# A change to a kernel

A Trainium2 kernel in Tile. Each change is traced through the code before it is run; then its result is given, and at the end why.

## The inputs

From the reference program:

~~~python
D_MODEL = 1024
BATCH = 1
SEQ = 256
DEPTH = 1
PLE_DIM = 256
D_FF = 2816
N_HEADS = 8
N_KV_HEADS = 2
HEAD_DIM = 64
HEADS_PER_GROUP = N_HEADS // N_KV_HEADS
NSA_WIDTH = N_HEADS * HEAD_DIM
KV_WIDTH = N_KV_HEADS * HEAD_DIM
S5_WIDTH = D_MODEL - NSA_WIDTH
S5_GROUP = 16
S5_GROUPS = S5_WIDTH // S5_GROUP
S5_STATE = 64
CMP_LEN = 32
CMP_STRIDE = 16
CMP_HIDDEN = 256
SEL_BLOCK = 64
SEL_TOPK = 16
WINDOW = 512
Q_BLOCK = 128
ROPE_THETA = 10000.0
RMS_EPS = 1e-6
NEG = -1e30
BIG = 1e9
IN_COLS = NSA_WIDTH + 6 * KV_WIDTH + 3 * N_HEADS + S5_WIDTH
DEPTH_2 = 2
CTX_LEN = 256
GRID_W = 64
N_BRANCH = 3
BRANCH_W = D_MODEL // 2
RET_HEADS = 4
RET_DK = BRANCH_W // RET_HEADS
DIFF_HEADS = 4
DIFF_DV = BRANCH_W // DIFF_HEADS
DIFF_DQK = DIFF_DV // 2
MLP_GROUPS = 4
MLP_GW = BRANCH_W // MLP_GROUPS
CHUNK = 128
RET_CHUNK = 128
ROPE_BASE = 10000.0
EPS = 1e-6
KV_SIZES = (BRANCH_W, BRANCH_W, BRANCH_W, BRANCH_W)
REST_SIZES = (BRANCH_W,) * 7 + (N_BRANCH * D_MODEL,)
def setup_inputs(seed=0):
    out = dict(first_inputs(seed))
    for name, value in second_inputs(seed + 1).items():
        if name != "x":
            out[name + "_2"] = value
    return out
def setup_inputs(seed=0):
    import zlib
    import numpy as np
    out = dict(_drawn_inputs(seed))
    spreads = {}
    factors = {'norm_mix': 3.14,
     'cmp_pe_k': 8.0,
     'cmp_pe_v': 2.784,
     's5_a_re': 8.0,
     's5_a_im': 2.718,
     's5_log_dt': 2.754,
     's5_b_re': 3.87,
     's5_b_im': 3.838,
     's5_c_re': 3.842,
     's5_c_im': 3.794,
     's5_b_glu': 8.0,
     'norm_ffn2': 2.827,
     'norm_ple': 6.127,
     'g_post_2': 2.675,
     'diff_lambda_q_2': 4.123,
     'diff_lambda_k_2': 8.0}
    for name, (base, spread) in spreads.items():
        noise = np.random.default_rng([zlib.crc32(name.encode()), seed]).standard_normal(out[name].shape)
        drawn = base * np.exp(spread * noise) if base else spread * noise
        out[name] = jnp.asarray(drawn.astype(out[name].dtype))
    for name, factor in factors.items():
        out[name] = (out[name] * factor).astype(out[name].dtype)
    return out
~~~

## The kernel

This version passes the check below. Parts that the changes do not touch are left out, as marked.

~~~python
import contextlib
import math
import numpy as np
import concourse.bacc as bacc
import concourse.bass as bass
import concourse.tile as tile
from concourse import mybir
from concourse.bass_utils import run_bass_kernel_spmd
F32 = mybir.dt.float32
F32R = mybir.dt.float32r
AF = mybir.ActivationFunctionType
ALU = mybir.AluOpType
AX = mybir.AxisListType
T = 256
D = 1024
# ... lines 16 to 34 left out
def _cst_layout():
# ... lines 36 to 41 left out
    )):
# ... lines 43 to 46 left out
        sizes.append(o)
# ... lines 48 to 107 left out
def _layout(i):
# ... lines 109 to 132 left out
    a["cb"] = np.broadcast_to(np.stack([i["c_2"][0], i["c_ctx_2"]])[None], (128, 2, D))
# ... lines 134 to 142 left out
    kc, vc, ks, vs, kw, vw = (w[:, 512 + 128 * n:640 + 128 * n] for n in range(6))
    g = w[:, 1280:1304].reshape(D, 8, 3).transpose(0, 2, 1).reshape(D, 24)
    u = w[:, 1304:1816]
    a["w_inB"] = _wb(np.concatenate([u, q, kc, ks, kw, vc], 1))
# ... lines 147 to 172 left out
    rk, rv, dk, dv, rq, rg, dq, dg, mu, mv, mg = s
    ml = w[:, :, 5632:8704]
    for l in range(2):
        a[f"wB{l}"] = _wb(np.concatenate([x[l] for x in (rk, rq, dk, dq, mu, mg)], 1))
        for nm, x in (("rk", rk), ("rv", rv), ("dv", dv), ("mv", mv), ("rg", rg), ("dg", dg)):
# ... lines 178 to 202 left out
BOFF = {"rk": 0, "rq": 4, "dk": 8, "dq": 12, "mu": 16, "mg": 20}
class Kern:
    def __init__(self, tc, nc, a, out):
        self.tc, self.nc, self.a, self.out = tc, nc, a, out
    def run(self):
        tc, nc = self.tc, self.nc
        with (
            tc.tile_pool(name="cst", bufs=1) as cst,
            tc.tile_pool(name="wr", bufs=3) as self.wr,
            tc.tile_pool(name="wh", bufs=3) as self.wh,
            tc.tile_pool(name="wl", bufs=3) as self.wl,
            tc.tile_pool(name="res", bufs=1) as self.res,
            tc.tile_pool(name="pair", bufs=1) as self.pairs,
            tc.tile_pool(name="nrm", bufs=2) as self.nrm,
            tc.tile_pool(name="cper", bufs=1) as self.cper,
            tc.tile_pool(name="dram", bufs=1, space=bass.MemoryType.DRAM) as dram,
            tc.tile_pool(name="mm", bufs=2, space=PSUM) as self.mm,
            tc.tile_pool(name="sm", bufs=2, space=PSUM) as self.sm,
            tc.tile_pool(name="ps2", bufs=2, space=PSUM) as self.ps2,
        ):
# ... lines 223 to 250 left out
            self.nrx = nrx.enter_context(tc.tile_pool(name="nrx", bufs=2, side="right"))
            with tc.tile_pool(name="s5c", bufs=1) as s5c:
                with tc.tile_pool(name="fe1", bufs=2, side="right") as fe:
# ... lines 254 to 256 left out
                ca = contextlib.ExitStack()
                self.ca = ca.enter_context(tc.tile_pool(name="ca", bufs=1, side="right"))
# ... lines 259 to 261 left out
            ca.close()
            self.every, self.half = EV_F2, H_F2
            with tc.tile_pool(name="kvp", bufs=1) as self.kvp:
                with tc.tile_pool(name="plep", bufs=1, side="right") as plep:
# ... lines 266 to 290 left out
    def split(self, src, shape, pools=None):
        nc = self.nc
        wr, wh, wl = pools or (self.wr, self.wh, self.wl)
# ... lines 294 to 298 left out
        if self.wrx and (self.nsplit % 4 == 1 if self.wx1 else self.nsplit % 5 in WX):
            wr = wh = wl = self.wrx
            xb = 1 if self.wx1 else None
        raw = wr.tile([128, 1024], F32, tag="raw", name="raw", bufs=xb)
        hi = wh.tile([128, 1024], F32R, tag="hi", name="hi", bufs=xb)
        lo = wl.tile([128, 1024], F32R, tag="lo", name="lo", bufs=xb)
        nc.sync.dma_start(raw[:, :n].rearrange(pat, **kw), src)
        nc.scalar.copy(hi[:, :n], raw[:, :n])
# ... lines 307 to 309 left out
        if cut:
            nc.gpsimd.tensor_tensor(lo[:, n - cut:n], raw[:, n - cut:n], hi[:, n - cut:n].bitcast(F32), op=ALU.subtract)
        eng.tensor_tensor(lo[:, :n - cut], raw[:, :n - cut], hi[:, :n - cut].bitcast(F32), op=ALU.subtract)
# ... lines 313 to 316 left out
        nc.tensor.matmul(ps, lh, rh, start=start, stop=False)
        nc.tensor.matmul(ps, lh, rl, start=False, stop=False)
        nc.tensor.matmul(ps, ll, rh, start=False, stop=stop)
    def tile_b(self, ps, w, pair, k0=0, first=True, last=True):
        wh, wl = w
# ... lines 322 to 326 left out
    def proj_b(self, w_ap, m0, pair, evac, alt=False):
        nk = w_ap.shape[2]
        for i in range(2):
            if alt:
                ps = self.sd("mmb").rearrange("p (a b) -> p a b", a=2)
            else:
                ps = self.mm.tile([128, 2, T], F32, tag="mm", name="mmb")
            for e in range(2):
                w = self.split(w_ap[m0 + 2 * i + e], (nk, 128))
                self.tile_b(ps[:, e, :], w, pair)
            evac(i, ps)
    def proj_a(self, w_ap, n, pair, kstep):
        ps = [self.mm.tile([128, 2, T], F32, tag="mm", name="mma").rearrange("p a b -> p (a b)") for _ in range(2)]
        xh, xl = pair
        for k0 in range(0, 8, kstep):
            kk = min(kstep, 8 - k0)
            wh, wl = self.split(w_ap[:, k0:k0 + kk, :], (kk, n))
            for t in range(2):
                for k in range(kk):
                    s = slice(t * 128, t * 128 + 128)
# ... lines 347 to 351 left out
    def new_pair(self, n, tag, pool=None):
        pool, bufs = (pool, 1) if pool and tag != "yg" else (pool or self.pairs, 1)
        return (pool.tile([128, n, T], F32R, tag=tag + "h", name=tag + "h", bufs=bufs),
                pool.tile([128, n, T], F32R, tag=tag + "l", name=tag + "l", bufs=bufs))
    def pair_from(self, pair, k, src):
        nc = self.nc
        nc.scalar.copy(pair[0][:, k, :], src)
        nc.vector.tensor_tensor(pair[1][:, k, :], src, pair[0][:, k, :].bitcast(F32), op=ALU.subtract)
    def gained(self, h, g, tag):
        nc = self.nc
        pair = self.new_pair(8, tag)
# ... lines 363 to 367 left out
    def sumsq(self, tiles, call=False, scale=None, acc=None, pre=False, first=False):
# ... lines 369 to 386 left out
        V = self.nc.vector
# ... lines 388 to 393 left out
        ps = self.sm.tile([128, 512], F32, tag="sm", name="bs")[:, :T]
        self.nc.tensor.matmul(ps, self.c("ones"), acc, start=True, stop=True)
        return ps
    def rstd(self, acc, site, eps=1e-6):
        nc = self.nc
        r = self.nrm.tile([128, T], F32, tag="rstd", name="rstd")
        if site in RT:
# ... lines 401 to 405 left out
            (nc.scalar.copy if RC else nc.vector.tensor_copy)(r, ps)
# ... lines 407 to 424 left out
    def scaled(self, h, g, r, tag, p):
        nc = self.nc
        pair = self.new_pair(8, tag)
# ... lines 428 to 434 left out
    def ffn(self, h, n, gain, l, fe, s5c=None, plep=None, rstd=None):
        nc = self.nc
        V = nc.vector
# ... lines 438 to 443 left out
        with self.tc.tile_pool(name="ffn" + n, bufs=2) as p, self.tc.tile_pool(name="fps" + n, bufs=2, space=PSUM) as fps:
            self.bg = [self.wmod(l, p, (1, 0) if l else (1,))]
            gp = {}
            def up(m):
# ... lines 448 to 463 left out
                nc.scalar.copy(gh, t)
# ... lines 465 to 487 left out
            def mid():
# ... lines 489 to 496 left out
                self.cpair1 = self.modulated(self.stream(self.ctx1), self.mods[1], 1, "A")
                for n in range(2):
                    nc.sync.dma_start(self.spill[n], self.cpair1[n].bitcast(F32))
# ... lines 500 to 506 left out
    def rope(self, p, ps, n, dst, cos, sin, half):
# ... lines 508 to 510 left out
        for a in range(128 // half):
            b = a ^ 1
            nc.scalar.copy(rot[b * half:(b + 1) * half], ps[a * half:(a + 1) * half, :n, :])
# ... lines 514 to 516 left out
    def mixer(self, h):
        with self.tc.tile_pool(name="mix", bufs=1) as p:
            return self.mixer_in(h, p)
    def mixer_in(self, h, p):
# ... lines 521 to 528 left out
        pair = self.gained(h, "mix", "A")
# ... lines 530 to 539 left out
        rp = tc.tile_pool(name="rope", bufs=2)
# ... lines 541 to 547 left out
        wB = self.a["w_inB"]
        def ev_u(i, ps):
            nc.vector.tensor_tensor(uT[:, 2 * i:2 * i + 2, :], ps, rb2, op=ALU.mult)
        self.proj_b(wB, 0, pair, ev_u, 0 in MA)
        def ev_q(i, ps):
            self.rope(rp_, ps, 2, qT[:, 2 * i:2 * i + 2, :], cosr, sinr, 32)
        self.proj_b(wB, 4, pair, ev_q, 1 in MA)
        def ev_k(i, ps):
            if i == 0:
                self.rope(rp_, ps, 2, kk[:, 0:2, :], cosr, sinr, 32)
            else:
                self.rope(rp_, ps, 1, kk[:, 2:3, :], cosr, sinr, 32)
                nc.vector.tensor_tensor(kk[:, 3, :], ps[:, 1, :], rstd, op=ALU.mult)
        self.proj_b(wB, 8, pair, ev_k, 2 in MA)
# ... lines 562 to 567 left out
        opair = self.new_pair(8, "A")
        with (
            tc.tile_pool(name="s5", bufs=2) as sp,
            tc.tile_pool(name="nsa", bufs=2) as np_,
            tc.tile_pool(name="s5p", bufs=1, space=PSUM) as self.s5p,
# ... lines 573 to 576 left out
        with tc.tile_pool(name="glu", bufs=2) as gp:
# ... lines 578 to 593 left out
    def s5_setup(self, sp, tp):
        nc, tc = self.nc, self.tc
        C = lambda nm: sp.tile([128, 16], F32, name="s5" + nm, tag="s5" + nm, bufs=1)
        V = nc.vector
# ... lines 598 to 603 left out
        are, aim = self.v("are"), self.v("aim")
# ... lines 605 to 650 left out
        for hf in range(2):
            hs = slice(8 * hf, 8 * hf + 8)
            bb = lambda z: z[:, hs, None].to_broadcast([128, 8, 32])
            tmp = tp.tile([128, T], F32, tag="t", name="ctmp").rearrange("p (a b) -> p a b", a=8)
            G.tensor_tensor(cr[:, hs, :], craws[0][:, hs, :], bb(br), op=ALU.mult)
            G.tensor_tensor(tmp, craws[1][:, hs, :], bb(bi), op=ALU.mult)
            G.tensor_tensor(cr[:, hs, :], cr[:, hs, :], tmp, op=ALU.subtract)
            tmp = tp.tile([128, T], F32, tag="t", name="ctmp").rearrange("p (a b) -> p a b", a=8)
            G.tensor_tensor(ci[:, hs, :], craws[0][:, hs, :], bb(bi), op=ALU.mult)
            G.tensor_tensor(tmp, craws[1][:, hs, :], bb(br), op=ALU.mult)
            G.tensor_tensor(ci[:, hs, :], ci[:, hs, :], tmp, op=ALU.add)
        nc.vector.tensor_scalar(ci, ci, -1.0, None, op0=ALU.mult)
        self.s5t = f, r, braw, cr, ci
    def s5(self, sp, uT):
        nc = self.nc
        V, G = nc.vector, nc.gpsimd
        tt = lambda o, x, y, op: V.tensor_tensor(o, x, y, op=op)
        f, r, braw, cr, ci = self.s5t
        for j in range(4):
            psy = self.s5p.tile([128, 512], F32, name="psy")[:, :T]
            for qq in range(4):
# ... lines 672 to 688 left out
                pb = self.s5p.tile([128, 512], F32, name="pbu").rearrange("p (a b) -> p a b", a=2)
                for ri in range(2):
                    nc.tensor.matmul(pb[:, ri, :], braw[q0:q0 + 32, j, ri, :], uT[q0:q0 + 32, j, :],
                                     start=True, stop=True, tile_position=(q0, 0))
                tt(t1, pb[:, 0, :], co, ALU.mult)
                tt(t2, pb[:, 1, :], si, ALU.mult)
                tt(t3, pb[:, 1, :], co, ALU.mult)
                tt(t4, pb[:, 0, :], si, ALU.mult)
# ... lines 697 to 700 left out
                V.tensor_tensor_scan(zr, rb, t1, 0.0, ALU.mult, ALU.add)
                V.tensor_tensor_scan(zi, rb, t3, 0.0, ALU.mult, ALU.add)
                u1, u2, u3, u4 = W("u1"), W("u2"), W("u3"), W("u4")
                tt(u1, zr, co, ALU.mult)
                tt(u2, zi, si, ALU.mult)
                tt(u3, zr, si, ALU.mult)
                tt(u4, zi, co, ALU.mult)
                G.tensor_tensor(u1, u1, u2, op=ALU.subtract)
                G.tensor_tensor(u3, u3, u4, op=ALU.add)
                nc.tensor.matmul(psy[q0:q0 + 32, :], cr[:, pr, :], u1, start=True, stop=False, tile_position=(0, q0))
                nc.tensor.matmul(psy[q0:q0 + 32, :], ci[:, pr, :], u3, start=False, stop=True, tile_position=(0, q0))
            y = W("y")
            V.scalar_tensor_tensor(y, uT[:, j, :], self.v("s5d", j), psy, op0=ALU.mult, op1=ALU.add)
            w = self.gelu2(lambda nm: W(nm), y, T)
            nc.vector.tensor_scalar(uT[:, j, :], w, 0.5, None, op0=ALU.mult)
    def glu(self, sp, yg, opair):
        nc = self.nc
        V = nc.vector
        ypair = self.new_pair(4, "yg", sp)
        for j in range(4):
            self.pair_from(ypair, j, yg[:, j, :])
        hb = sp.tile([128, 4], F32, name="hb")
        V.tensor_scalar(hb, self.v("bglu"), 0.5, None, op0=ALU.mult)
        def ev(i, ps):
            for e2 in range(2):
                m = 2 * i + e2
                t = sp.tile([128, T], F32, tag="gt", name="gt")
                nc.scalar.activation(t, ps[:, e2, :], AF.Tanh, scale=0.5, bias=hb[:, m:m + 1])
                V.scalar_tensor_tensor(t, t, 1.0, yg[:, m, :], op0=ALU.add, op1=ALU.mult)
                nc.scalar.mul(opair[0][:, 4 + m, :], t, 0.5)
                V.scalar_tensor_tensor(opair[1][:, 4 + m, :], t, 0.5, opair[0][:, 4 + m, :].bitcast(F32),
                                       op0=ALU.mult, op1=ALU.subtract)
# ... lines 733 to 739 stand in the diff
        for g in range(2):
            for rp in range(2):
                for a in range(2):
                    s = slice(64 * g, 64 * g + 64)
                    nc.vector.tensor_tensor(
                        blk[64 * rp:64 * rp + 64, 8 * a:8 * a + 8, g, :].rearrange("p b c -> p c b"),
                        v[s, a:a + 15, :, rp],
                        pe[s, rp, 8 * a:8 * a + 8][:, None, :].to_broadcast([64, 15, 8]), op=ALU.add)
# ... lines 748 to 754 stand in the diff
                nc.tensor.matmul(ps, blk[:, rr, :, :].rearrange("p a b -> p (a b)"), raw[:, r, :],
                                 start=rr == 0, stop=rr == 15)
        w = self.gelu2(lambda nm: p.tile([30, T], F32, tag=nm, name=nm, bufs=1), ps, T)
        pt = self.sm.tile([128, 512], F32, tag="sm", name="cpt")
        for m in range(2):
            nc.tensor.transpose(pt[:, 32 * m:32 * m + 30], w[:, 128 * m:128 * m + 128], self.c("ident")[:30, :30])
            hid_cb(m, pt[:, 32 * m:32 * m + 30])
    def nsa(self, p, qT, kk, vtok, gate, opair):
        nc = self.nc
        V = nc.vector
        ident = self.c("ident")
        wk2 = p.tile([128, 2, 128], F32, name="wk2", bufs=1)
        nc.sync.dma_start(wk2, self.a["wck2"])
        wv2 = p.tile([128, 2, 64], F32, name="wv2", bufs=1)
        nc.sync.dma_start(wv2, self.a["wcv2"])
        hidk = p.tile([128, 2, 30], F32, name="hidk", bufs=1)
        self.compress(p, "k", kk[:, 0, :], lambda m, w: nc.scalar.mul(hidk[:, m, :], w, 0.5))
        psk = self.sm.tile([128, 512], F32, tag="sm", name="psk")[:, :30]
        for m in range(2):
            nc.tensor.matmul(psk, wk2[:, m, :], hidk[:, m, :], start=m == 0, stop=m == 1)
        kcm = p.tile([128, 15], F32, name="kcm", bufs=1)
        nc.scalar.copy(kcm[0:64], psk[0:64, 0:15])
        nc.scalar.copy(kcm[64:128], psk[64:128, 15:30])
        hidv = p.tile([128, 2, T], F32, tag="hidv", name="hidv", bufs=1).rearrange("p m (g a c) -> p m g a c", g=2, a=4)
        nc.gpsimd.memset(hidv, 0.0)
        def cb(m, w):
            for g in range(2):
                nc.scalar.mul(hidv[:, m, g, :, 0:15],
                              w[:, 15 * g:15 * g + 15][:, None, :].to_broadcast([128, 4, 15]), 0.5)
        self.compress(p, "v", kk[:, 3, :], cb)
        psv = self.sm.tile([128, 512], F32, tag="sm", name="psv")[:, :128]
        for g in range(2):
# ... lines 787 to 790 left out
        nc.scalar.copy(vcm, psv)
        psc = []
        for e in range(2):
            pe_ = self.sm.tile([128, 512], F32, tag="sm", name="psc")[:, :128].rearrange("p (t h c) -> p t h c", t=2, h=4)
            psc.append(pe_)
            s = slice(64 * e, 64 * e + 64)
# ... lines 797 to 804 left out
        ca = self.c("cadd").rearrange("p (t c) -> p t c", t=2)[:, :, None, :].to_broadcast([128, 2, 8, 15])
        cm = self.c("cmul").rearrange("p (t c) -> p t c", t=2)[:, :, None, :].to_broadcast([128, 2, 8, 15])
        sb = st[:, :, :, None].to_broadcast([128, 2, 8, 15])
        with (self.tc.high_priority(HPS) if HPS else contextlib.nullcontext()):
            for e in range(2):
                V.tensor_tensor(sc[:, :, 4 * e:4 * e + 4, :], psc[e][:, :, :, 0:15], ca[:, :, 0:4, :], op=ALU.add)
# ... lines 811 to 820 left out
        for t in range(2):
            for hh in range(2):
                nc.tensor.transpose(pst[:, hh * 256 + t * 128:hh * 256 + t * 128 + 128],
                                    pc[:, t, 4 * hh:4 * hh + 4, :].rearrange("p h c -> p (h c)"), ident)
        pcT = p.tile([128, 2, T], F32, name="pcT", bufs=1)
        nc.scalar.copy(pcT, pst.rearrange("p (a b) -> p a b", a=2))
        mask = self.c("mask")
        for i in range(4):
            po = self.sm.tile([128, 512], F32, tag="sm", name="psO").rearrange("p (a b) -> p a b", a=2)
            a = 32 * i
            for t in range(2):
# ... lines 832 to 835 left out
                for e in range(2):
                    s = slice(64 * e, 64 * e + 64)
# ... lines 838 to 855 left out
                for kt in range(t + 1):
# ... lines 857 to 860 left out
                    nc.scalar.copy(pT[:, kt, :, :, :], pt)
                ts_ = slice(128 * t, 128 * t + 128)
# ... lines 863 to 868 left out
            for e in range(2):
                s = slice(64 * e, 64 * e + 64)
                nc.scalar.copy(opair[0][s, i, :], po[s, e, :])
# ... lines 872 to 880 left out
    def ple(self, p, h, pp):
        with self.tc.tile_pool(name="plps", bufs=2, space=PSUM) as pps:
# ... lines 883 to 885 left out
        pair = self.gained(h, "ple", "B")
# ... lines 887 to 902 left out
        V = self.nc.vector
# ... lines 904 to 906 left out
        V.tensor_tensor(self.gfe, g, g, op=ALU.mult)
        self.rsq(self.gfe, self.gfe, 1.0, p=0.5)
        V.tensor_tensor(self.gfm, g, self.mods[0][:, 8:16, 0], op=ALU.mult)
    def final_norm(self, h, mod):
# ... lines 911 to 913 left out
        pair = self.new_pair(8, "B")
# ... lines 915 to 925 left out
    def wmod(self, l, pool, js):
        nc = self.nc
        mod = self.mods[l]
        cb = pool.tile([128, len(js), D], F32, tag="cb", name="cb", bufs=1)
        self.after(cb[:, 0, 0:1])
        j0 = min(js)
        nc.sync.dma_start(cb, self.a["cb"][:, j0:j0 + len(js), :])
        nc.scalar.activation(cb, cb, AF.Silu)
# ... lines 934 to 936 left out
        for m in range(24):
# ... lines 938 to 942 left out
            for j in jj:
                o = w if j == jj[-1] else pool.tile([128, D], F32, tag="mp", name="mp", bufs=1)
                nc.vector.tensor_tensor_reduce(o, w, cb[:, j - j0, :], 1.0, 0.0, ALU.mult, ALU.add, mod[:, m, j:j + 1])
            yield
        js_ = slice(j0, j0 + len(js))
        n = len(js)
        b = self.v("bmod")[:, 24 * l:24 * l + 24]
        V = nc.vector
# ... lines 951 to 955 left out
    def modulated(self, x, mod, which, tag):
        nc = self.nc
        r = self.rstd(self.sumsq([x] * 8, call=True, pre=PQ & 4), 6)
        pair = self.new_pair(8, tag)
        for k in range(8):
            t = self.nrx.tile([128, T], F32, tag="mt", name="mt")
            nc.vector.tensor_tensor(t, x(k), r, op=ALU.mult)
            nc.vector.tensor_scalar(t, t, mod[:, 8 + k, which:which + 1], mod[:, k, which:which + 1],
# ... lines 964 to 973 left out
            t = self.nrx.tile([128, T], F32, tag="cx", name="cx")
# ... lines 975 to 979 left out
    def decays(self):
        nc = self.nc
        V = nc.vector
        C = lambda nm, n=16: self.cper.tile([128, n], F32, name="dec" + nm)
# ... lines 984 to 987 left out
        V.tensor_tensor(e, e, x, op=ALU.min)
        nc.scalar.activation(e, e, AF.Exp)
        V.tensor_scalar(s, e, 2.0, None, op0=ALU.add)
        V.reciprocal(s, s)
        V.tensor_tensor(s, s, e, op=ALU.mult)
        V.tensor_tensor(q, s, s, op=ALU.mult)
# ... lines 994 to 997 left out
        V.tensor_tensor(p, p, s, op=ALU.mult)
        lg = C("lg")
        V.tensor_scalar(lg, x, 0.0, None, op0=ALU.min)
        V.tensor_tensor(lg, lg, p, op=ALU.subtract)
        self.lg = lg
        lg257 = q
        V.tensor_scalar(lg257, lg, 257.0, None, op0=ALU.mult)
# ... lines 1005 to 1008 left out
        self.kdec = self.cper.tile([128, 2, 2, 4, 2], F32, name="kdec")
        for l in range(2):
            for d, nm in ((0, "jf"), (1, "jb")):
                for hh in range(4):
                    c = 8 * l + 4 * d + hh
                    nc.scalar.activation(self.kdec[:, l, d, hh, :], self.c(nm), AF.Exp, scale=lg[:, c:c + 1])
# ... lines 1015 to 1019 left out
        sm = self.cper.tile([128, 4], F32, name="lams")
        V.tensor_reduce(sm, pr, AX.X, ALU.add)
        nc.scalar.activation(sm, sm, AF.Exp)
        self.nlam = self.cper.tile([128, 2], F32, name="nlam")
# ... lines 1024 to 1027 left out
            V.tensor_scalar(self.nlam[:, l:l + 1], self.nlam[:, l:l + 1], -li, None, op0=ALU.add)
    def ctx_proj(self):
        self.p = self.ca
        pair = self.cpair0
        d = self.diff_proj(0, pair, True)
        r = self.ret_proj(0, pair, True)
        return pair, d, r
    def ctx_rest(self, st):
        pair, d, r = st
        with self.tc.tile_pool(name="cb", bufs=1) as self.p, self.tc.tile_pool(name="cbq", bufs=2) as self.q, self.tc.tile_pool(
            name="cbp", bufs=2, space=PSUM
        ) as self.pp:
            self.load_cst(1, self.p)
            self.every, self.half = EV_CB, H_CB
            self.decays()
            self.cdk, self.cdv = d[0], d[1]
            self.bg = [self.wmod(0, self.q, (0,))]
            self.layer(0, pair, None, 1, None, r, d, self.ca, self.ca)
            self.drain()
    def x_layers(self, x):
        nc = self.nc
        with self.tc.tile_pool(name="b2", bufs=1) as self.p, self.tc.tile_pool(name="b2q", bufs=2) as self.q, self.tc.tile_pool(
            name="b2p", bufs=2, space=PSUM
        ) as self.pp:
            self.load_cst(1, self.p)
            self.load_cst(2, self.p)
            if WB:
                self.wrx, self.wx1 = self.q, True
            self.every, self.half = EV_B2, H_B2
            self.qb = self.p.tile([128, 2, 4, T], F32R, name="qb")
            self.zero_half(self.qb)
            cpair = self.cpair1
            pair = self.final_norm(x, self.mods[0])
# ... lines 1061 to 1071 stand in the diff
        if r is None:
            r = self.ret_proj(l, pair, False)
        sg = self.gate_tok(l, "rg", pair)
        oret = self.ret_attn(l, *r, st, sg)
        if which:
            self.st = self.ret_states(0, r[0], r[1])
        if d is None:
            d = self.diff_proj(l, pair, False)
        sg = self.gate_tok(l, "dg", pair)
        odif = self.diff_attn(l, *d, None if which else self.cdk, None if which else self.cdv, sg, bool(which))
        mp = self.mlp_proj(l, pair)
        p0, self.p = self.p, ypool or self.p
        ys = [self.feat_tile(f"y{n}") for n in range(2)]
        self.p = p0
        bg = self.mlp_apply(*mp)
        self.merge_branch(l, pair, 0, oret, ys, bg=bg, which=which)
        for _ in bg:
            pass
        omlp = self.new_pair(4, "op", self.p)
        for g in range(4):
            self.pair_from(omlp, g, mp[3][:, g, :])
        self.merge_branch(l, pair, 1, omlp, ys, which=which)
        yp = []
        self.merge_branch(l, pair, 2, odif, ys, yp, ypool=ypool, which=which)
        if not l and not which:
            self.cpair1 = self.new_pair(8, "A")
            for n in range(2):
                self.nc.gpsimd.dma_start(self.cpair1[n], self.spill[n])
        if l:
            xt, grow = self.token_major(x)
        if l:
            return self.merge_tok(yp, xt, grow)
        return self.merge(l, yp, x, which, opool or self.p)
    def states(self, l, krow, rv):
        nc = self.nc
        st = (self.kvp if l else self.cper).tile([128, 2, 4, 128], F32, name="st")
        for d in range(2):
            ps = self.sm.tile([128, 512], F32, tag="sm", name="pss").rearrange("p (h c) -> p h c", h=4)
            for hh in range(4):
                for t in range(2):
                    kd = (self.kvp if l else self.p).tile([128, 128], F32, tag="kd", name="kd", bufs=2)
                    nc.scalar.activation(kd, krow(t, hh), AF.Copy, scale=self.kdec[:, l, d, hh, t:t + 1])
                    nc.tensor.matmul(ps[:, hh, :], kd, rv[:, t, hh * 128:hh * 128 + 128], start=t == 0, stop=t == 1)
            nc.vector.tensor_copy(st[:, d, :, :], ps)
        return st
    def tok_proj(self, l, nm, pair, tag="V"):
        nc = self.nc
        ps = self.proj_a(self.a[f"wA{l}{nm}"], 512, pair, 2)
        dst = self.tok_tile(tag + nm, tag)
        for t in range(2):
            nc.scalar.copy(dst[:, t, :], ps[t])
        return dst
    def feat_tile(self, name, tag="F", dt=F32):
        if tag != "F":
            return self.cper.tile([128, 4, T], dt, tag=tag, name=name)
        return self.p.tile([128, 4, T], dt, tag="F", name=name, bufs=self.nbuf("F"))
    def tok_tile(self, name, tag="V"):
        if tag != "V":
            return self.cper.tile([128, 2, 512], F32, tag=tag, name=name)
# ... lines 1131 to 1137 stand in the diff
        return self.q.tile([128, 2, T], F32, tag="at", name=name, bufs=4)
    def t1(self, name):
        return self.q.tile([128, T], F32, tag="t1", name=name, bufs=3)
    def th(self, name):
        return self.q.tile([128, T], F32, tag="th", name=name, bufs=2)
    def tq(self, name):
        return self.q.tile([128, T], F32, tag="tq", name=name, bufs=2)
    def td(self, name, n):
        return self.q.tile([128, n], F32, tag=name, name=name, bufs=1)
    def sd(self, name):
        return self.ps2.tile([128, 512], F32, tag="sd", name=name)
    def feat_proj(self, l, nm, pair, rope=None, tag="F"):
        nc = self.nc
        dst = self.feat_tile("f" + nm, tag)
        def ev(i, ps):
            d = dst[:, 2 * i:2 * i + 2, :]
            if rope is None:
                nc.scalar.copy(d, ps)
            else:
                cos, sin, half = rope
                self.rope(self.t2, ps, 2, d, self.c(cos), self.c(sin), half)
        self.proj_b(self.a[f"wB{l}"], BOFF[nm], pair, ev)
        return dst
    def stacked_proj(self, l, nm, pair, rope, pool, tag, stack):
        dst = pool.tile([128, 2, 4, T], F32R, tag=tag, name="s" + nm, bufs=1)
        def ev(i, ps):
            if rope:
                t = self.t2("rd")
                cos, sin, half = rope
                self.rope(self.t2, ps, 2, t, self.c(cos), self.c(sin), half)
                ps = t
            stack(ps, (dst,), slice(2 * i, 2 * i + 2))
        self.proj_b(self.a[f"wB{l}"], BOFF[nm], pair, ev)
        return dst
    def stack_k(self, src, d, hs):
        nc = self.nc
        for m in range(2):
            a, b = slice(64 * m, 64 * m + 64), slice(64 - 64 * m, 128 - 64 * m)
            nc.scalar.copy(d[0][a, m, hs, :], src[a])
            nc.vector.tensor_tensor(d[0][b, m, hs, :], src[a], d[0][a, m, hs, :].bitcast(F32), op=ALU.subtract)
    def stack_q(self, src, qa, qb, hs):
        nc = self.nc
        for m in range(2):
            a, b = slice(64 * m, 64 * m + 64), slice(64 - 64 * m, 128 - 64 * m)
            nc.scalar.copy(qa[a, m, hs, :], src[a])
            (nc.gpsimd if QP & (1 << m) else nc.vector).tensor_copy(qa[b, m, hs, :], qa[a, m, hs, :])
            nc.vector.tensor_tensor(qb[a, m, hs, :], src[a], qa[a, m, hs, :].bitcast(F32), op=ALU.subtract)
    def zero_half(self, q):
        for m in range(2):
            self.nc.gpsimd.memset(q[64 - 64 * m:128 - 64 * m, m].bitcast(F32), 0.0)
    def gate_proj(self, l, nm, pair):
        nc = self.nc
        dst = self.p.tile([128, 4, T], F32, tag="sg", name="sg" + nm, bufs=2)
        def ev(i, ps):
            d = dst[:, 2 * i:2 * i + 2, :]
            t = self.t2("gt")
            nc.scalar.activation(t, ps, AF.Tanh, scale=0.5)
            nc.vector.scalar_tensor_tensor(d, t, 1.0, ps, op0=ALU.add, op1=ALU.mult)
        self.proj_b(self.a[f"wB{l}"], BOFF[nm], pair, ev)
# ... lines 1197 to 1200 left out
        for t, ps in enumerate(self.proj_a(self.a[f"wA{l}{nm}"], 512, pair, 2)):
# ... lines 1202 to 1207 left out
    def kv_state(self, l, rk, rv):
        return self.states(l, lambda t, hh: rk[:, t, hh * 128:hh * 128 + 128], rv)
    def head_out(self, po, sg, opair, i, fac):
# ... lines 1211 to 1218 left out
        for t in range(2):
            o = self.th("hot").rearrange("p (a b) -> p a b", a=2)
            for e in range(2):
                hh = 2 * i + e
                nc.vector.scalar_tensor_tensor(o[:, e, :], po[:, t, e, :], ss[:, t, e:e + 1],
                                               sg[:, t, hh * 128:hh * 128 + 128], op0=ALU.mult, op1=ALU.mult)
                nc.tensor.transpose(pt[:, e, t * 128:t * 128 + 128], o[:, e, :], self.c("ident"))
        hi, lo = (z[:, 2 * i:2 * i + 2, :] for z in opair)
        nc.scalar.mul(hi, pt, 0.5 * fac)
        nc.vector.scalar_tensor_tensor(lo, pt, 0.5 * fac, hi.bitcast(F32), op0=ALU.mult, op1=ALU.subtract)
    def ret_proj(self, l, pair, is_ctx):
        rope = None if is_ctx else ("cosr", "sinr", 64)
        rk = self.feat_proj(l, "rk", pair, rope)
        rv = self.tok_proj(l, "rv", pair)
        rq = self.feat_proj(l, "rq", pair, rope)
        return rk, rv, rq
    def ret_attn(self, l, rk, rv, rq, st, sg):
        nc = self.nc
        opair = self.new_pair(4, "op", self.p)
        G = nc.gpsimd
        for i in range(2):
            po = self.pp.tile([128, 512], F32, tag="po", name="rpo").rearrange("p (t e b) -> p t e b", t=2, e=2)
            for e in range(2):
                hh = 2 * i + e
                cf, cb = 8 * l + hh, 8 * l + 4 + hh
# ... lines 1244 to 1249 left out
                lf, lb = self.lg[:, cf:cf + 1], self.lg[:, cb:cb + 1]
# ... lines 1251 to 1257 left out
                for jt in range(2):
                    nc.tensor.matmul(ps[:, jt, :], rk[:, hh, jt * 128:jt * 128 + 128], rq[:, hh, :],
                                     start=True, stop=True)
                    nc.vector.scalar_tensor_tensor(P[:, jt, :], ps[:, jt, :], 128.0 ** -0.5,
                                                   dec[:, 128 - 128 * jt:384 - 128 * jt], op0=ALU.mult, op1=ALU.mult)
                qd = []
                for d in range(0 if st is None else 2):
                    z = self.tq("qd")
                    if d == 0:
                        nc.scalar.activation(z, self.c("t1"), AF.Exp, scale=self.lg[:, cf:cf + 1])
                    else:
                        nc.scalar.activation(z, self.c("t1"), AF.Exp, scale=self.nlg[:, cb:cb + 1],
                                             bias=self.lg257[:, cb:cb + 1])
                    G.tensor_tensor(z, z, rq[:, hh, :], op=ALU.mult)
                    qd.append(z)
                for t in range(2):
                    s = slice(t * 128, t * 128 + 128)
                    for jt in range(2):
                        nc.tensor.matmul(po[:, t, e, :], P[:, jt, s], rv[:, jt, hh * 128:hh * 128 + 128],
                                         start=jt == 0, stop=jt == 1 and st is None)
                    for d, z in enumerate(qd):
                        nc.tensor.matmul(po[:, t, e, :], z[:, s], st[:, d, hh, :], start=False, stop=d == 1)
            self.head_out(po, sg, opair, i, 1.0)
        return opair
    def ret_states(self, l, rk, rv):
        nc = self.nc
        tr = []
        for t in range(2):
            pt = self.sm.tile([128, 512], F32, tag="sm", name="rkt")
            for hh in range(4):
                nc.tensor.transpose(pt[:, hh * 128:hh * 128 + 128], rk[:, hh, t * 128:t * 128 + 128], self.c("ident"))
            s = self.q.tile([128, 2, T], F32, tag="rP", name="rkr", bufs=2).rearrange("p a b -> p (a b)")
            nc.scalar.copy(s, pt)
# ... lines 1291 to 1301 stand in the diff
        dq = self.stacked_proj(l, "dq", pair, rope, self.pairs, "Ah", lambda s, d, hs: self.stack_q(s, *d, qb, hs)), qb
        return dk, dv, dq
    def diff_attn(self, l, dk, dv, dq, cdk, cdv, sg, is_ctx):
# ... lines 1305 to 1317 stand in the diff
        li = 0.8 - 0.6 * math.exp(-0.3 * l)
        for i in range(2):
            po = self.pp.tile([128, 512], F32, tag="po", name="dpo").rearrange("p (t e b) -> p t e b", t=2, e=2)
            for e in range(2):
                hh = 2 * i + e
                for t in range(2):
                    aT = self.q.tile([128, 4, 128], F32, tag="aT", name="aT")
                    pm = []
                    l_ = self.q.tile([128, 2], F32, tag="dl", name="dl")
                    mx = self.q.tile([128, 2], F32, tag="dm", name="dm")
                    for m in range(2):
                        ps = self.sd("dps")
# ... lines 1330 to 1335 stand in the diff
                        V.tensor_scalar(mx[:, m:m + 1], mx[:, m:m + 1], -0.125, None, op0=ALU.mult)
                        pp = self.at(f"dp{m}").rearrange("p a b -> p (a b)")[:, :nk]
                        nc.scalar.activation(pp, ps[:, :nk], AF.Exp, bias=mx[:, m:m + 1], scale=0.125,
                                             accum_out=l_[:, m:m + 1])
                        pm.append(pp)
                    V.reciprocal(l_, l_)
                    V.tensor_tensor(l_[:, 1:2], l_[:, 1:2], self.nlam[:, l:l + 1], op=ALU.mult)
                    V.tensor_scalar(pm[0], pm[0], l_[:, 0:1], None, op0=ALU.mult)
                    V.scalar_tensor_tensor(pm[0], pm[1], l_[:, 1:2], pm[0], op0=ALU.mult, op1=ALU.add)
                    pt = self.sd("dpt").rearrange("p (k q) -> p k q", q=128)
                    for kt in range(nkt):
                        nc.tensor.transpose(pt[:, kt, :], pm[0][:, kt * 128:kt * 128 + 128], self.c("ident"))
                    nc.scalar.copy(aT[:, :nkt, :], pt[:, :nkt, :])
                    for kt in range(nkt):
                        nc.tensor.matmul(po[:, t, e, :], aT[:, kt, :],
                                         vs[kt // 2][:, kt % 2, hh * 128:hh * 128 + 128],
                                         start=kt == 0, stop=kt == nkt - 1)
            self.head_out(po, sg, opair, i, 1.0 - li)
        return opair
    def mlp_proj(self, l, pair):
        nc = self.nc
        V = nc.vector
        ps = self.proj_a(self.a[f"wA{l}mv"], 512, pair, 2)
        vn = self.tok_tile("vn")
        for t in range(2):
            nc.scalar.copy(vn[:, t, :], ps[t])
        for t in range(2):
            b = self.q.tile([128, 6], F32, tag="bn", name="bn")
            mv = self.q.tile([128, 2], F32, tag="bmv", name="bmv")
            V.bn_stats(b, vn[:, t, :])
            V.bn_aggr(mv, b)
            self.rsq(mv[:, 1:2], mv[:, 1:2], 1.0)
            V.tensor_scalar(vn[:, t, :], vn[:, t, :], mv[:, 0:1], mv[:, 1:2], op0=ALU.subtract, op1=ALU.mult)
# ... lines 1369 to 1372 left out
        mu = self.feat_proj(l, "mu", pair)
        return vn, ws, bs, mu, self.gate_proj(l, "mg", pair)
    def mlp_apply(self, vn, ws, bs, mu, sg):
        nc = self.nc
        V = nc.vector
        for g in range(4):
            ps = self.pp.tile([128, 512], F32, tag="po", name="mps")[:, :T].rearrange("p (a b) -> p a b", a=2)
            for c in range(2):
                nc.tensor.matmul(ps[:, c, :], vn[:, c, g * 128:g * 128 + 128], ws[:, g, :], start=True, stop=True)
            t = self.t1("mlt").rearrange("p (a b) -> p a b", a=2)
            V.tensor_tensor(t, ps, bs[:, g, :][:, None, :].to_broadcast([128, 2, 128]), op=ALU.add)
            tf = t.rearrange("p a b -> p (a b)")
            V.scalar_tensor_tensor(mu[:, g, :], tf, 0.5, mu[:, g, :], op0=ALU.mult, op1=ALU.mult)
            V.tensor_tensor(mu[:, g, :], mu[:, g, :], sg[:, g, :], op=ALU.mult)
            yield
    def merge_branch(self, l, pair, b, ob, ys, out=None, bg=iter(()), ypool=None, which=0):
        nc = self.nc
        V = nc.vector
        for m in range(8):
            ps = self.mmp(m % 2 and b in AB, "mmm")
            self.tile_b(ps[:, 0, :], self.split(self.a[f"wml{l}"][8 * b + m], (8, 128)), pair)
            self.tile_b(ps[:, 1, :], self.split(self.a[f"wbo{l}"][b, m], (4, 128)), ob)
            if m % MG == MG1:
                next(bg, None)
            if which:
                self.tick()
            y = ys[m // 4][:, m % 4, :]
            t = self.t1("yt")
            nc.scalar.activation(t, ps[:, 0, :], AF.Tanh, scale=0.5)
            if b == 0:
                V.scalar_tensor_tensor(y, t, 1.0, ps[:, 1, :], op0=ALU.add, op1=ALU.mult)
                continue
            V.scalar_tensor_tensor(t, t, 1.0, ps[:, 1, :], op0=ALU.add, op1=ALU.mult)
            if out is None:
                nc.gpsimd.tensor_tensor(y, y, t, op=ALU.add)
                continue
            V.tensor_tensor(y, y, t, op=ALU.add)
            if m == 0:
                his = self.new_pair(4, "op", self.p)
            if m % 4 == 0:
                p0, self.p = self.p, ypool or self.p
                out.append((his[m // 4], self.feat_tile(f"ylo{m // 4}", dt=F32R)))
                self.p = p0
            hi, lo = out[m // 4]
            nc.scalar.mul(hi[:, m % 4, :], y, 0.5)
            V.scalar_tensor_tensor(lo[:, m % 4, :], y, 0.5, hi[:, m % 4, :].bitcast(F32), op0=ALU.mult,
                                   op1=ALU.subtract)
    def token_row(self, s):
        nc = self.nc
        dg = self.t2("dg")[:, 0, :].rearrange("p (a b) -> p a b", a=2)
        nc.vector.tensor_tensor(dg, self.c("ident")[:, None, :].to_broadcast([128, 2, 128]),
                                s[:, :, None].to_broadcast([128, 2, 128]), op=ALU.mult)
        ps = self.sm.tile([128, 512], F32, tag="sm", name="row")[:, :T]
        nc.tensor.matmul(ps, self.c("ones"), dg.rearrange("p a b -> p (a b)"), start=True, stop=True)
        return ps
    def step(self, x, out, sums):
        nc = self.nc
        V = nc.vector
        ps = self.sm.tile([128, 512], F32, tag="sm", name="cols")[:, :16].rearrange("p (n t c) -> p n t c", n=4, t=2)
        for n, a in enumerate(sums):
            for t in range(2):
                nc.tensor.matmul(ps[:, n, t, :], a[:, t * 128:t * 128 + 128], self.c("ones")[:, 0:2],
                                 start=True, stop=True)
        so, sg, sxg, sx = (ps[:, n, :, 0] for n in range(4))
        z = self.q.tile([128, 3, 2], F32, tag="stp", name="stp", bufs=1)
        r, r1, t = (z[:, n, :] for n in range(3))
        self.rsq(r, so, 1.0 / D)
        pr = self.token_row(r)
        V.tensor_tensor(t, sg, r, op=ALU.mult)
        V.scalar_tensor_tensor(t, sxg, 2.0, t, op0=ALU.mult, op1=ALU.add)
        V.tensor_tensor(t, t, r, op=ALU.mult)
        V.tensor_tensor(t, t, sx, op=ALU.add)
        V.tensor_scalar(t, t, 0.0, None, op0=ALU.max)
        self.rsq(r1, t, 1.0 / D)
        pr1 = self.token_row(r1)
        pair = self.new_pair(8, "B")
        mod = self.mods[1]
        self.gate_x = True
        for m in range(8):
# ... lines 1452 to 1464 left out
    def token_major(self, x):
        nc = self.nc
        xt = self.pairs.tile([128, 8, T], F32, tag="Ah", name="xt", bufs=1).rearrange("p a b -> p (a b)").rearrange("p (t n) -> p t n", t=2)
        grow = self.feat_tile("grow").rearrange("p a b -> p (a b)")
        nc.gpsimd.dma_start(grow, self.grow.rearrange("a p -> (a p)")[None, :].to_broadcast([128, D]))
        for t in range(2):
            for m0 in (0, 4):
# ... lines 1472 to 1475 left out
                nc.scalar.copy(xt[:, t, m0 * 128:m0 * 128 + 512], ps)
        return xt, grow
    def merge_tok(self, yp, xt, grow):
        nc = self.nc
        V = nc.vector
        o = self.pairs.tile([128, 8, T], F32, tag="Al", name="ot", bufs=1).rearrange("p a b -> p (a b)").rearrange("p (t n) -> p t n", t=2)
        ss = self.q.tile([128, 2, 3], F32, tag="stp", name="ss", bufs=1)
        for n, (c0, cn) in enumerate(((0, 512), (512, 256), (768, 256))):
            ps = [self.mmp(n == 1, "mmw").rearrange("p a b -> p (a b)")[:, :cn] for t in range(2)]
            kk = 1024 // cn
            for k0 in range(0, 8, kk):
                wh, wl = self.split(self.a["wo1"][:, k0:k0 + kk, c0:c0 + cn], (kk, cn))
                for t in range(2):
                    s = slice(t * 128, t * 128 + 128)
# ... lines 1490 to 1493 left out
            for t in range(2):
# ... lines 1495 to 1497 left out
                if n < 2:
                    continue
# ... lines 1500 to 1502 left out
                if t == 0:
# ... lines 1504 to 1507 left out
                    continue
                with self.tc.issue_after(pre.ins):
                    for e, c, rr in ((0, 512, r0), (1, 0, r), (1, 512, r)):
                        s = slice(c, c + 512)
                        V.scalar_tensor_tensor(xt[:, e, s], o[:, e, s], rr, xt[:, e, s], op0=ALU.mult, op1=ALU.add)
                        nc.sync.dma_start(self.out[:, e, s], xt[:, e, s])
    def merge(self, l, yp, x, which, opool):
        nc = self.nc
        V = nc.vector
        mod = self.mods[l]
        outs = []
        for n in range(2):
            p0, self.p = self.p, self.p if n else opool
            outs.append(self.feat_tile(f"o{n}"))
            self.p = p0
        out = lambda m: outs[m // 4][:, m % 4, :]
        j = 1 if which else 0
# ... lines 1525 to 1535 left out
        step = l == 0 and not which
        if step:
            sx, sg, sxg = self.th("sx"), self.td("dec", 384)[:, :T], self.tq("sxg")
# ... lines 1539 to 1554 left out
        for m in range(8):
# ... lines 1556 to 1558 left out
            if which:
# ... lines 1560 to 1562 left out
                continue
# ... lines 1564 to 1577 left out
~~~

## The check

Each version is built for the chip and then run in the instruction-level simulator with its race detector on. The run must end, and the outputs must be finite and agree with the reference within bounds. A version can fail by a data race, a semaphore race, a deadlock, NaN or inf, wrong values, a read of memory that it has not written, or a refusal by the build. The simulator fills memory that was never written with NaN and refuses most reads of bytes that still belong to an earlier tile. Tile gives a tile its slot at its first write; tiles of one tag take their slots in the order in which the code first writes them, while other ready work may be reordered; a deadlock over slots is found when the kernel is built. The race detector takes semaphore waits and drains, with what follows from them, as order. Queue order serves between TensorE's matmuls and transposes, except in the row-tile case below; on another engine it does not order a compute instruction's write after an earlier compute instruction's read, whatever the distance. It also counts as data races, when nothing orders them, two engines on one PSUM bank and 32-partition quadrant, reads included; two matmuls from different row tiles of one tiling mode into one bank and quadrant; and two Pool instructions in which different Q7 cores both read or both write the same 16 partitions, the cores being counted from each operand's start partition. A wait on an engine's compute instruction covers its earlier compute instructions. Most reads of SBUF or PSUM bytes last written under another tensor's name are refused, padding included.

## Change 1, to the kernel above

~~~diff
--- before.py
+++ after.py
@@ -733,7 +733,7 @@
         self.proj_b(self.a["wglu"], 0, ypair, ev)
     def compress(self, p, n, src, hid_cb):
         nc = self.nc
-        pe = p.tile([128, 2, 16], F32, tag="pe", name="pe")
+        pe = p.tile([128, 2, 16], F32, tag="pe", name="pe", bufs=1)
         nc.sync.dma_start(pe, self.a["pe" + n].rearrange("p (a b) -> p a b", a=2))
         blk = p.tile([128, 2, 2, T], F32, tag="s_", name="blk").rearrange("p a b c -> p (a b c)")[:, :480].rearrange("p (a b c) -> p a b c", a=16, b=2)
         v = src.rearrange("p (c b r) -> p c b r", b=8, r=2)
@@ -748,7 +748,7 @@
         ps = self.sm.tile([128, 512], F32, tag="sm", name="cps")[:30, :T]
         w1 = self.a[f"wc{n}1"]
         for r4 in range(4):
-            raw = self.wr.tile([128, 1024], F32, tag="raw", name="cw").rearrange("p (a b) -> p a b", a=4)
+            raw = p.tile([128, 4, T], F32, tag="cw", name="cw", bufs=2)
             nc.sync.dma_start(raw, w1[:, 4 * r4:4 * r4 + 4, :])
             for r in range(4):
                 rr = 4 * r4 + r
@@ -1061,11 +1061,14 @@
             kv = self.tok_proj(1, "rv", cpair)
             rk = self.kv_rk(1, cpair)
             r = self.ret_proj(0, pair, False)
+            raw, self.cdk = self.cdk, self.p.tile([128, 2, 4, T], F32R, tag="kc", name="kc")
+            for i in range(2):
+                self.stack_k(raw[:, 2 * i:2 * i + 2, :], (self.cdk,), slice(2 * i, 2 * i + 2))
             st = [self.st, self.kv_state(1, rk, kv)]
             for l in range(2):
                 if l:
                     self.cdv = self.tok_proj(1, "dv", self.cpair1, tag="cdv")
-                    self.cdk = self.stacked_proj(1, "dk", self.cpair1, None, self.cper, "cdk", self.stack_k)
+                    self.cdk = self.stacked_proj(1, "dk", self.cpair1, None, self.p, "kc", self.stack_k)
                 pair = self.layer(l, pair, x, 0, st[l], r=None if l else r)
     def layer(self, l, pair, x, which, st, r=None, d=None, opool=None, ypool=None):
         ys = None
@@ -1131,7 +1134,7 @@
         p = self.kvp if self.p.name == "b2" else self.p
         return p.tile([128, 2, 512], F32, tag="V", name=name, bufs=2 if p is self.kvp else 1)
     def nbuf(self, tag):
-        return {"ca": {"F": 3, "V": 1}, "cb": {"F": 1, "V": 1}, "b2": {"F": 4, "V": 2}}[self.p.name][tag]
+        return {"ca": {"F": 2, "V": 1}, "cb": {"F": 1, "V": 1}, "b2": {"F": 4, "V": 2}}[self.p.name][tag]
     def t2(self, name):
         return self.q.tile([128, 2, T], F32, tag="t2", name=name, bufs=3)
     def at(self, name):
@@ -1291,11 +1294,19 @@
             tr.append(s)
         return self.states(l, lambda t, hh: tr[t][:, hh * 128:hh * 128 + 128], rv)
     def diff_proj(self, l, pair, is_ctx):
+        nc = self.nc
         rope = None if is_ctx else ("cosd", "sind", 32)
         if is_ctx:
-            dk = self.stacked_proj(l, "dk", pair, None, self.cper, "cdk", self.stack_k)
+            dk = self.feat_proj(l, "dk", pair, rope, tag="cdk")
             dv = self.tok_proj(l, "dv", pair, tag="cdv")
-            return dk, dv, self.feat_proj(l, "dq", pair, rope)
+            dq = self.p.tile([128, 2, 4, T], F32, name="dqz")
+            self.zero_half(dq)
+            def ev(i, ps):
+                for m in range(2):
+                    a = slice(64 * m, 64 * m + 64)
+                    nc.scalar.copy(dq[a, m, 2 * i:2 * i + 2, :], ps[a])
+            self.proj_b(self.a[f"wB{l}"], BOFF["dq"], pair, ev)
+            return dk, dv, dq
         dk = self.stacked_proj(l, "dk", pair, rope, self.pairs, "Al", self.stack_k)
         dv = self.tok_proj(l, "dv", pair)
         qb = self.qb
@@ -1305,13 +1316,6 @@
         nc = self.nc
         V = nc.vector
         ks, vs = ([dk], [dv]) if is_ctx else ([cdk, dk], [cdv, dv])
-        if is_ctx:
-            raw, dq = dq, self.new_pair(8, "A")
-            dq = [x.rearrange("p (m h) t -> p m h t", m=2) for x in dq]
-            self.zero_half(dq[1])
-            for n in range(2):
-                hs = slice(2 * n, 2 * n + 2)
-                self.stack_q(raw[:, hs, :], *dq, hs)
         opair = self.new_pair(4, "od", self.p)
         nk = 256 * len(ks)
         nkt = nk // 128
@@ -1330,6 +1334,9 @@
                         tq = slice(t * 128, t * 128 + 128)
                         for b, kt_ in enumerate(ks):
                             pb = ps[:, 256 * b:256 * b + 256]
+                            if is_ctx:
+                                nc.tensor.matmul(pb, dq[:, m, hh, tq], kt_[:, hh, :], start=True, stop=True)
+                                continue
                             nc.tensor.matmul(pb, dq[0][:, m, hh, tq], kt_[:, m, hh, :], start=True, stop=False)
                             nc.tensor.matmul(pb, dq[1][:, m, hh, tq], kt_[:, m, hh, :], start=False, stop=True)
                         V.tensor_reduce(mx[:, m:m + 1], ps[:, :nk], AX.X, ALU.max)
~~~

### Trace

1. The diff, in order.
- `compress`: `pe` goes to `bufs=1`. The weight chunk moves from `self.wr` tag `raw` to `p` (pool `nsa`), tag `cw`, `[128, 4, T]` F32, 4 KiB per partition, two slots.
- `x_layers`: a new F32R tile, tag `kc`, in pool `b2` (8 KiB), filled by `stack_k` from the old `self.cdk`. The layer 1 `dk` projection goes to `self.p`, tag `kc`, instead of `cper` tag `cdk`.
- `nbuf`: pool `ca`, tag `F`, goes from 3 slots to 2.
- `diff_proj`, context case: `dk` becomes a plain F32 `[128, 4, T]` in `cper` tag `cdk` (4 KiB). `dq` becomes a zero-padded F32 `[128, 2, 4, T]` called `dqz` (8 KiB) in `self.p`, which is `ca`.
- `diff_attn`: the context restacking block is removed, and the context score becomes one F32 matmul.

2. `compress`. `raw` is `[128, 4, 256]`, the same shape as the DMA source `w1[:, 4 * r4:4 * r4 + 4, :]`. The matmul reads `raw[:, r, :]`, 256 columns written by that DMA. Trips r4=0 and 1 take the two slots, and r4=2 waits for the four matmuls of r4=0, which wait on nothing later. With `pe` at one slot, the second call ("v") writes `pe` after the eight adds of the first call have read it; the first call's work does not need the second's. No cycle arises here.

3. Context `dk`. `feat_proj(..., tag="cdk")` reaches `feat_tile`, whose `if tag != "F"` branch gives a `cper` tile. With `rope` None, `ev` copies both halves: i=0 fills heads 0-1, i=1 heads 2-3. All 4 × 256 columns are written.

4. Does `dqz` hold an unwritten part? `zero_half` for m=0 clears partitions 64-127 of `q[:, 0]`, and for m=1 partitions 0-63 of `q[:, 1]`. `ev` writes partitions 0-63 of m=0 and 64-127 of m=1 for heads 0-1 and then 2-3. The union is the whole tile. The bitcast to F32 of an F32 tile keeps the width. The GpSimd memset touches SBUF only, which is legal.

5. Context scores. `dq[:, m, hh, tq]` is `[128, 128]` and `kt_[:, hh, :]` is `[128, 256]`, both F32. The zeros remove the other half of the head, so the product is the 64-wide dot product. `ks` has length 1 here, so `pb` is columns 0-255 of one bank. `start=True, stop=True` overwrites, as the Trainium skill's PSUM page describes for `first_mm`. The `continue` leaves the loop over `ks` only; the reduce still follows.

6. `kc`. `raw, self.cdk = self.cdk, self.p.tile(...)` evaluates the right side first, so `raw` is the context `dk`. `stack_k` with i=0 and 1 covers heads 0-3. For m=0 it writes partitions 0-63 (hi) and 64-127 (lo); for m=1 the reverse. The subtraction has both SBUF inputs starting at the same partition `a`, so the VectorE hazard of inputs in different quadrants does not arise. The output starts at `b`, as in the existing rope path. In layer 1, the second `kc` tile waits for the layer 0 score matmuls, which are earlier code and need nothing from it.

7. Removed block in `diff_attn`. It used the pair `A` tag as a scratch for context `dq`; its copies and memset go together with that tile. The only later reader in the context case was the score matmul, now fed by `dqz`. Nothing else printed depended on it.

8. Space: `ca` gains 8 KiB and loses 4, `cper` loses 4, `nsa` gains 8, `b2` gains 8. The pool totals and several tiles are in left-out lines, so no sum can be formed.

9. `nbuf`: are two `F` slots enough in `ca`? In `ctx_proj` the `F` tiles are now `frk` and `frq`; formerly `fdq` was the third. Two suffice up to there. But `ctx_rest` calls `self.layer(0, pair, None, 1, None, r, d, self.ca, self.ca)`, so `opool` and `ypool` are also `ca`.

10. In `layer`, `p0, self.p = self.p, ypool or self.p` precedes `ys = [self.feat_tile(f"y{n}") for n in range(2)]`, so `y0` and `y1` are `F` tiles of `ca` with `bufs=self.nbuf("F")` = 2. They first get written in branch 0, m=0 and m=4. By then `rk` and `rq` have had their reads in `ret_attn` and `ret_states`, so `y0` and `y1` take both slots. Branch 1 updates both in place; branch 2 reads both again.

11. Branch 2 passes `ypool=ypool`. At m=0 the code runs `out.append((his[m // 4], self.feat_tile(f"ylo{m // 4}", dt=F32R)))` with `self.p` set to `ca`: a third tile of tag `F`. Its first write is `V.scalar_tensor_tensor(lo[:, m % 4, :], y, 0.5, hi...)` at m=0. Could `y0` be freed before it? `y0` is read as `y` by that same write, and again by the `lo` writes at m=1, 2 and 3, all into `ylo0`. Those cannot run until `ylo0` has a slot. Could `y1` be freed instead? Its last reads are the `lo` writes at m=4 to 7 into `ylo1`, first written after `ylo0`. So each slot is released only by an instruction that needs `ylo0` placed first.

12. Reordering does not help: the adds into `y` at m=1 to 7 may run ahead, yet the final reads of `y0` and `y1` are the `lo` writes themselves. With three slots the former code had `y0`, `y1`, `ylo0`, and `ylo1` at m=4 reused `y0` after m=3, so the count of 3 was exactly what this phase needed.

13. The same shortage shows in `merge`: `o0` is an `F` tile from `opool`, `ca`, and its lines in the loop are left out. It is not needed for the finding.

14. Weighing. The projections, zero padding and score arithmetic hold. The slot cycle of `ylo0` against `y0` and `y1` in the context layer is certain on every schedule and would be found while slots are assigned at build. A space refusal cannot be shown from the printed lines. The forecast is a deadlock over the `F` slots of pool `ca`.

Verdict before the run: it deadlocks (chance of passing: 4 in 100).

### Result

The version deadlocked.

~~~text
DeadlockException: Deadlock detected!
Tile cx_8163 (needed by I-8164, InstDMACopy from kernel.py::977) is waiting for a slot of tag 'cx' (without tag= or offset=, a tile's tag is its name) of pool 'nrx' (bufs=2); all of that tag's slots are held by cx_8149, cx_8156.
Tile ylo0_7448 (needed by I-7450, InstTensorScalarPtr from kernel.py::1425) is waiting for a slot of tag 'F' of pool 'ca' (bufs=2); all of that tag's slots are held by y0_6459, y1_6460.
Tile hi_7968 (needed by I-7971, InstTensorCopy from kernel.py::306) is waiting for a slot of tag 'hi' (without tag= or offset=, a tile's tag is its name) of pool 'wh' (bufs=3); all of that tag's slots are held by hi_7862, hi_7881, hi_7933.
Tile raw_8072 (needed by I-8075, InstDMACopy from kernel.py::305) is waiting for a slot of tag 'raw' (without tag= or offset=, a tile's tag is its name) of pool 'wr' (bufs=3); all of that tag's slots are held by raw_7967, raw_8002, raw_8037.
If the tiles on a line above must be live at the same time, raise bufs= for their tag or give some of them another tag.
  line 1581, in kernel: nc, arrays = build(inputs)
  line 1577, in build: with tile.TileContext(nc, schedule_with_timeline_sim=True) as tc:
~~~

## Trying a fix

Steps 9 to 11 found this: `ylo0_7448`, first written by I-7450, waits on tag `F` of `ca`, whose two slots `y0_6459` and `y1_6460` hold. The `cx`, `hi` and `raw` waits likely follow. `dqz` is dead by branch 2; its 8 KiB can hold both `ylo` halves.

~~~diff
--- before.py
+++ after.py
@@ -1417,8 +1417,9 @@
             if m == 0:
                 his = self.new_pair(4, "op", self.p)
+                if ypool:
+                    los = ypool.tile([128, 2, 4, T], F32R, tag="dqz", name="ylo")
             if m % 4 == 0:
-                p0, self.p = self.p, ypool or self.p
-                out.append((his[m // 4], self.feat_tile(f"ylo{m // 4}", dt=F32R)))
-                self.p = p0
+                lo = los[:, m // 4, :, :] if ypool else self.feat_tile(f"ylo{m // 4}", dt=F32R)
+                out.append((his[m // 4], lo))
             hi, lo = out[m // 4]
             nc.scalar.mul(hi[:, m % 4, :], y, 0.5)
~~~

The `lo` writes now wait only for the score matmuls that read `dqz`, all earlier, so `y0` and `y1` can end and `o0` can take a freed slot. All eight columns blocks are written before `merge` reads them, and no pool grows. The left-out `merge` lines should accept a slice. The left-out lines are the main remaining risk; a pass is more likely. Chance of passing: 72 in 100.

The patched version passed the check.

The run confirms that the slot cycle is gone, that `merge` accepts the slice and that the space suffices; it was not run on a chip. The patch cures the fault and gives up no part of the change, but `ylo0` and `ylo1` share one slot. The forecast's "wait only for the score matmuls" holds for the slot alone: the `lo` writes also wait for the writes of `y` and `hi` that they read. Its `merge` remark guessed at left-out lines. By the count in step 12 a third `F` slot would also end the cycle, at 4 KiB more in `ca`; that was not run, so whether it fits is open.

## Why change 1 failed

The message gives the rule: tiles that must be live at the same time need that many slots of their tag. A slot cannot come free for a waiting instruction while the tile in it must still be read by that instruction, or by one that can only come after it, whatever the order of the rest. Before the change a third slot of `F` in `ca` protected these lines: `ylo0` took it, and `ylo1` could follow `y0`.

On a chip. The build stops while the instructions are being ordered, so no program exists and nothing reaches a chip.

The trace in hindsight. The forecast was right, by the real cause, and steps 10 and 11 decided it.

Step 8 left the space sum open because of left-out lines. The patched version grows no pool of the change and shrinks none, so its pass settles that the space suffices, and that `cw`, `kc` and the zero-padded scores pass the simulator.

Step 13 named the same shortage for `o0` in `merge`, whose lines are partly left out. The patched version keeps two `F` slots in `ca` but takes both `ylo` halves out of that tag, so `o0` finds room there; `o1` comes from `self.p`, which is pool `cb`.

To carry over. When a change lowers the slot count of a tag, list every tile that reaches it, also through pools passed as arguments such as `ypool`, and check that before the first write of each further tile some tile that holds a slot can have its last use, without needing that write.
